# A change to a kernel

A Trainium2 kernel in Tile. Each change is traced through the code before it is run; then its result is given, and at the end why.

## The inputs

From the reference program:

~~~python
D_MODEL = 1024
BATCH = 1
SEQ = 512
DEPTH = 2
N_META = 16
MIX_WIDTH = D_MODEL
FOX_WIDTH = MIX_WIDTH // 2
RET_WIDTH = MIX_WIDTH - FOX_WIDTH
FOX_HEAD_DIM = 64
FOX_HEADS = FOX_WIDTH // FOX_HEAD_DIM
RET_HEADS = 4
RET_HEAD_DIM = RET_WIDTH // RET_HEADS
D_FF = -(-8 * D_MODEL // (3 * 256)) * 256
BLOCK_Q = 128
RET_CHUNK = 128
ROPE_BASE = 10000.0
EPS = 1e-6
FGATE_BIAS_MEAN = 3.0
RET_LOG_GAMMA = tuple(math.log(1.0 - 2.0 ** (-5 - h)) for h in range(RET_HEADS))
IN_SIZES = (FOX_WIDTH, FOX_WIDTH, FOX_WIDTH, FOX_HEADS, RET_WIDTH, RET_WIDTH, RET_WIDTH, RET_WIDTH)
IN_COLS = sum(IN_SIZES)
SPLIT_POINTS = tuple(int(v) for v in np.cumsum(IN_SIZES)[:-1])
kernel_name = "hymba_fox_retnet_hybrid"
_drawn_inputs = setup_inputs
def setup_inputs(seed: int = 0) -> dict:
    key = jax.random.key(seed)
    ks = jax.random.split(key, 12)
    f32 = jnp.float32
    x = jax.random.normal(ks[0], (BATCH, SEQ, D_MODEL), f32)
    meta_tokens = jax.random.normal(ks[1], (N_META, D_MODEL), f32)
    attn_norm = 1.0 + 0.02 * jax.random.normal(ks[2], (DEPTH, D_MODEL), f32)
    w_in = jax.random.normal(ks[3], (DEPTH, D_MODEL, IN_COLS), f32) * D_MODEL ** -0.5
    b_fgate = FGATE_BIAS_MEAN + 0.5 * jax.random.normal(ks[4], (DEPTH, FOX_HEADS), f32)
    ret_gn = 1.0 + 0.02 * jax.random.normal(ks[5], (DEPTH, RET_WIDTH), f32)
    w_out = jax.random.normal(ks[6], (DEPTH, MIX_WIDTH, D_MODEL), f32) * MIX_WIDTH ** -0.5
    ffn_norm = 1.0 + 0.02 * jax.random.normal(ks[7], (DEPTH, D_MODEL), f32)
    w_gate = jax.random.normal(ks[8], (DEPTH, D_MODEL, D_FF), f32) * D_MODEL ** -0.5
    w_up = jax.random.normal(ks[9], (DEPTH, D_MODEL, D_FF), f32) * D_MODEL ** -0.5
    w_down = jax.random.normal(ks[10], (DEPTH, D_FF, D_MODEL), f32) * D_FF ** -0.5
    final_norm = 1.0 + 0.02 * jax.random.normal(ks[11], (D_MODEL,), f32)
    return {"x": x, "meta_tokens": meta_tokens, "attn_norm": attn_norm, "w_in": w_in,
            "b_fgate": b_fgate, "ret_gn": ret_gn, "w_out": w_out, "ffn_norm": ffn_norm,
            "w_gate": w_gate, "w_up": w_up, "w_down": w_down, "final_norm": final_norm}
def setup_inputs(seed=0):
    import zlib
    import numpy as np
    out = dict(_drawn_inputs(seed))
    spreads = {}
    factors = {'ret_gn': 4.224, 'ffn_norm': 2.727, 'final_norm': 2.824}
    for name, (base, spread) in spreads.items():
        noise = np.random.default_rng([zlib.crc32(name.encode()), seed]).standard_normal(out[name].shape)
        drawn = base * np.exp(spread * noise) if base else spread * noise
        out[name] = __import__('jax').numpy.asarray(drawn.astype(out[name].dtype))
    for name, factor in factors.items():
        out[name] = (out[name] * factor).astype(out[name].dtype)
    return out
~~~

## The kernel

This version passes the check below.

~~~python
import math
from contextlib import ExitStack
import numpy as np
import concourse.bass as bass
import concourse.tile as tile
from concourse import mybir
from concourse._compat import with_exitstack
F32 = mybir.dt.float32
F32R = mybir.dt.float32r
AF = mybir.ActivationFunctionType
ALU = mybir.AluOpType
D = 1024
NK = D // 128
SEQ = 512
META = 16
T = SEQ + META
DEPTH = 2
FH = 8
FP = FH // 2
RH = 4
DFF = 2816
NF = DFF // 128
ROUNDS = ((0, 8), (8, 16), (16, 22))
EPS = 1e-6
NBLK = SEQ // 128
PAD = 128 - META
TP = PAD + T
GAMMA = tuple(1.0 - 2.0 ** (-5 - h) for h in range(RH))
NEG = -1.0e30
HALF = T // 2
@with_exitstack
def hybrid_kernel(ctx, tc, x_t, w_in, w_fl, w_out, w_gate, w_up, w_down, vecs, b_fg, rope, decay, mask, ident, out_t):
    nc = tc.nc
    const = ctx.enter_context(tc.tile_pool(name="const", bufs=1))
    state = ctx.enter_context(tc.tile_pool(name="state", bufs=1))
    wp = ctx.enter_context(tc.tile_pool(name="wp", bufs=2))
    att = ctx.enter_context(tc.tile_pool(name="att", bufs=1))
    tmp = ctx.enter_context(tc.tile_pool(name="tmp", bufs=2))
    psd = ctx.enter_context(tc.tile_pool(name="psd", bufs=2, space=bass.MemoryType.PSUM))
    psa = ctx.enter_context(tc.tile_pool(name="psa", bufs=4, space=bass.MemoryType.PSUM))
    h = [state.tile([128, T], F32, name=f"h{k}") for k in range(NK)]
    idt = const.tile([128, 128], F32, name="idt")
    nc.gpsimd.dma_start(idt, ident)
    msk = const.tile([128, 128], F32, name="msk")
    nc.gpsimd.dma_start(msk, mask)
    vec = const.tile([128, vecs.shape[1]], F32, name="vec")
    nc.sync.dma_start(vec, vecs)
    bfg = const.tile([FH, DEPTH], F32, name="bfg")
    nc.gpsimd.dma_start(bfg, b_fg)
    ones = const.tile([128, 128], F32R, name="ones")
    nc.vector.memset(ones.bitcast(F32), 1.0)
    epsc = const.tile([128, 1], F32, name="epsc")
    nc.vector.memset(epsc, EPS)
    onec = const.tile([128, 1], F32, name="onec")
    nc.vector.memset(onec, 1.0)
    p_tiles = [state.tile([128, TP], F32, name=f"p{i}") for i in range(4)]
    pm_tiles = [state.tile([META, 128], F32, name=f"pm{i}") for i in range(2)]
    vt_tiles = [state.tile([128, TP], F32, name=f"vt{i}") for i in range(1)]
    for t in vt_tiles + pm_tiles + p_tiles:
        nc.vector.memset(t, 0.0)
    rot = {"p": 0, "pm": 0, "vt": 0}
    def take(lst, key):
        t = lst[rot[key] % len(lst)]
        rot[key] += 1
        return t
    def sv(t, real, p0=0, p1=128):
        if real:
            return t[p0:p1, META:T]
        return t[p0:p1, 0:T].rearrange("p (a b) -> p a b", a=2)
    def pv(ps, real, p0=0, p1=128):
        if real:
            return ps[p0:p1, 0, 0:SEQ]
        return ps[p0:p1, :, 0:HALF]
    def pieces(real):
        if real:
            return [(META, T)]
        return [(0, HALF), (HALF, T)]
    def vcol(c):
        return vec[:, c:c + 1]
    def split(hi, lo, src):
        nc.scalar.copy(hi, src)
        nc.vector.tensor_sub(lo, src, hi.bitcast(F32))
    jobs = []
    def fetch(j):
        job = jobs[j]
        if "raw" not in job:
            n = job["src"].shape[1]
            job["raw"] = wp.tile([128, NK, 128], F32, name="raw", tag="raw", bufs=3)
            for c0 in range(0, n, 4 if j == 0 else n):
                c1 = min(n, c0 + (4 if j == 0 else n))
                nc.sync.dma_start(job["raw"][:, c0:c1], job["src"][:, c0:c1])
    def convert(j):
        if j >= len(jobs) or "w" in jobs[j]:
            return
        job = jobs[j]
        fetch(j)
        n = job["src"].shape[1]
        hi = wp.tile([128, NK, 128], F32R, name="whi", tag="whi")
        lo = wp.tile([128, NK, 128], F32R, name="wlo", tag="wlo")
        sub = nc.gpsimd.tensor_sub if job["pool"] else nc.vector.tensor_sub
        for c0 in range(0, n, 4):
            c1 = min(n, c0 + 4)
            nc.scalar.copy(hi[:, c0:c1], job["raw"][:, c0:c1])
            sub(lo[:, c0:c1], job["raw"][:, c0:c1], hi[:, c0:c1].bitcast(F32))
        job["w"] = (hi, lo)
    def dense_steps(src, parts, pool=False, banks=False):
        j = len(jobs)
        jobs.append({"src": src, "pool": pool})
        def chunk(k0, k, n, xs, cols, ps, done):
            def go():
                convert(j)
                if k + k0 == 0:
                    convert(j + 1)
                if k == 0:
                    t = [psum_a() for _ in cols] if banks else psum()
                    ps.append(t)
                    ps.append(t if banks else [t[:, b] for b in range(2)])
                hi, lo = jobs[j]["w"]
                xh, xl = xs(k)
                for i, (w, x) in enumerate(((hi, xh), (hi, xl), (lo, xh))):
                    for b, (c0, c1) in enumerate(cols):
                        nc.tensor.matmul(ps[1][b][:, 0:c1 - c0], w[:, k0 + k, :], x[:, c0:c1],
                                         start=(k == 0 and i == 0), stop=(k == n - 1 and i == 2))
                if k == n - 1:
                    done(ps[0])
            return go
        steps = []
        for k0, xs, n, cols, done in parts:
            ps = []
            steps += [chunk(k0, k, n, xs, cols, ps, done) for k in range(n)]
        return steps
    def run(steps):
        for f in steps:
            f()
    def spread(steps, a, b):
        d = (b - a) / max(len(steps) - 1, 1)
        return [(a + i * d, f) for i, f in enumerate(steps)]
    def merge(base, *placed):
        todo = sorted((p for group in placed for p in group), key=lambda p: p[0])
        out = []
        for i, f in enumerate(base):
            while todo and todo[0][0] <= i:
                out.append(todo.pop(0)[1])
            out.append(f)
        return out + [f for _, f in todo]
    def psum():
        return psd.tile([128, 2, 512], F32, name="psd", tag="psd")
    def psum_a():
        return psa.tile([128, 512], F32, name="psa", tag="psa")
    tags = {"tq": ("w", 5), "xsw": ("w", 5), "sq": ("w", 5), "sd": ("w", 5), "ol": ("w", 5), "z": ("w", 5),
            "z2": ("w", 5), "sqh": ("w", 5), "sql": ("w", 5), "r": ("w", 5),
            "mixt": ("mixt", 1), "vr": ("vr", 1), "d": ("d", 2), "sg": ("sg", 1), "R": ("R", 1), "nwt": ("nwt", 1), "ss": ("nwt", 1)}
    def tt(name, dt=F32):
        tag, bufs = tags[name]
        return tmp.tile([128, T], dt, name=name, tag=tag, bufs=bufs)
    def at(tag, dt=F32R, shape=(128, T), bufs=None):
        return att.tile(list(shape), dt, name=tag, tag=tag, bufs=bufs)
    def col_parts(src, cols):
        c_all = slice(cols[0][0], cols[-1][1])
        sh = tt("sqh", F32R)
        sl = tt("sql", F32R)
        split(sh[:, c_all], sl[:, c_all], src[:, c_all])
        return sh, sl
    def col_rstd(parts, n, cols, rname):
        c_all = slice(cols[0][0], cols[-1][1])
        views = [psum_a()[:, 0:c1 - c0] for c0, c1 in cols]
        for i, s in enumerate(parts):
            for v, (c0, c1) in zip(views, cols):
                nc.tensor.matmul(v, ones, s[:, c0:c1], start=(i == 0), stop=(i == 1))
        r = tt(rname)
        a = tt("nwt")
        for v, (c0, c1) in zip(views, cols):
            nc.scalar.activation(r[:, c0:c1], v, AF.Ln, bias=epsc, scale=1.0 / n)
        nc.scalar.activation(r[:, c_all], r[:, c_all], AF.Exp, scale=-0.5)
        nc.vector.tensor_mul(a[:, c_all], r[:, c_all], r[:, c_all])
        for v, (c0, c1) in zip(views, cols):
            nc.vector.scalar_tensor_tensor(a[:, c0:c1], v, n * EPS, a[:, c0:c1], ALU.add, ALU.mult)
        nc.vector.scalar_tensor_tensor(r[:, c_all], a[:, c_all], 3.0 * n, r[:, c_all], ALU.subtract, ALU.mult)
        return r
    RSC = -1.0 / (2.0 * D)
    FULL = ((0, HALF), (HALF, T))
    REAL = ((META, T),)
    def scale_split(st, gcol, cols):
        c = slice(cols[0][0], cols[-1][1])
        st["x"] = []
        for k in range(NK):
            xh = state.tile([128, T], F32R, name=f"xh{k}", tag=f"xh{k}")
            xl = state.tile([128, T], F32R, name=f"xl{k}", tag=f"xl{k}")
            g = vcol(gcol + k)
            nc.scalar.activation(xh[:, c], h[k][:, c], AF.Copy, scale=g)
            nc.vector.scalar_tensor_tensor(xl[:, c], h[k][:, c], g, xh[:, c].bitcast(F32),
                                           ALU.mult, ALU.subtract)
            st["x"].append((xh, xl))
    def squares(st, cols):
        c = slice(cols[0][0], cols[-1][1])
        acc = tt("ss")
        for k in range(NK):
            if k == 0:
                nc.scalar.activation(acc[:, c], h[0][:, c], AF.Square)
            else:
                sq = tt("sq")
                nc.scalar.activation(sq[:, c], h[k][:, c], AF.Square)
                nc.vector.tensor_add(acc[:, c], acc[:, c], sq[:, c])
        st["parts"] = col_parts(acc, cols)
    def rstd(st, cols, rname="R"):
        st["R"] = col_rstd(st["parts"], D, cols, rname)
    FTAGS = [(f"mxh{i}", f"mxl{i}") for i in range(4)] + [("qs0", "qs1"), ("kh0", "kh1"), ("kl0", "kl1"),
                                                          ("rqh", "rql")]
    def f_tile(i):
        return at(FTAGS[i][0]), at(FTAGS[i][1])
    V_ATTN, V_FFN, V_FIN, V_GN = 0, 2 * NK, 4 * NK, 5 * NK
    ROWS = ((0, 64), (64, 128))
    def forget_gates(l, st):
        wfr = wp.tile([128, NK, FH], F32, name="wfr", tag="wfr", bufs=1)
        nc.sync.dma_start(wfr, w_fl[l])
        wf = at("pth", shape=(128, NK, 128))
        nc.gpsimd.memset(wf.bitcast(F32), 0.0)
        split(wf[:, :, 0:FH], wf[:, :, 32:32 + FH], wfr)
        psf = [psum_a() for _ in FULL]
        for i in range(2 * NK):
            k, part = i // 2, i % 2
            for ps, (c0, c1) in zip(psf, FULL):
                nc.tensor.matmul(ps[:, 0:c1 - c0], wf[:, k, :], st["x"][k][part][:, c0:c1],
                                 start=(i == 0), stop=(i == 2 * NK - 1))
        z = tt("z")[0:FH]
        z2 = tt("z2")[0:FH]
        for ps, (c0, c1) in zip(psf, FULL):
            nc.scalar.copy(z2[:, c0:c1], ps[32:32 + FH, 0:c1 - c0])
            nc.vector.tensor_add(z[:, c0:c1], ps[0:FH, 0:c1 - c0], z2[:, c0:c1])
        st["z"] = z
    def forget_sums(l, st):
        z = st["z"]
        z2 = tt("z2")[0:FH]
        nbfg = tmp.tile([FH, 1], F32, name="nbfg", tag="nbfg")
        nc.vector.tensor_scalar_mul(nbfg, bfg[:, l:l + 1], -1.0)
        nc.vector.scalar_tensor_tensor(z, z, RSC, st["R"][0:FH, :], ALU.mult, ALU.mult)
        nc.scalar.activation(z2, z, AF.Abs, bias=bfg[:, l:l + 1])
        nc.scalar.activation(z2, z2, AF.Exp, scale=-1.0)
        nc.scalar.activation(z2, z2, AF.Ln, bias=onec[0:FH])
        nc.scalar.activation(z, z, AF.Relu, scale=-1.0, bias=nbfg)
        nc.vector.tensor_add(z, z, z2)
        nc.vector.tensor_tensor_scan(z2, z, z, 0.0, ALU.add, ALU.max)
        st["cdr"] = tc.dram_tile([FH, T], F32, name=f"cdr{l}")
        nc.sync.dma_start(st["cdr"], z2)
    def silu(t, last=False):
        nc.scalar.activation(t, t, AF.Silu)
        if last:
            tc.keep_in_program_order(nc.scalar.preload_act_table_set("natural_log_exp_and_others"))
    def transpose_into(src, offs, parts=128, width=128):
        out = []
        for j0 in range(0, len(offs), 4):
            grp = offs[j0:j0 + 4]
            ps = psum_a()
            for j, o in enumerate(grp):
                nc.tensor.transpose(ps[:, 128 * j:128 * j + parts], src[:, o:o + width], idt[0:parts, 0:parts])
            out.append((j0, len(grp), ps[:, 0:128 * len(grp)].rearrange("p (j q) -> p j q", j=len(grp))))
        return out
    def fox_dense(l, g, ly, real, st):
        QC = REAL if real else FULL
        def q_done(ps):
            tq = tt("tq")
            nc.vector.scalar_tensor_tensor(sv(tq, real), pv(ps, real), RSC / 8.0, sv(ly["R"], real), ALU.mult, ALU.mult)
            st["q"] = []
            for s in range(2):
                t = at(f"qs{s}")
                a0, a1 = ROWS[s]
                b0, b1 = ROWS[1 - s]
                nc.scalar.copy(sv(t, real, a0, a1), sv(tq, real, a0, a1))
                nc.vector.tensor_sub(sv(t, real, b0, b1), sv(tq, real, a0, a1), sv(t, real, a0, a1).bitcast(F32))
                st["q"].append(t)
        def k_done(ps):
            tk = tt("tq")
            nc.vector.scalar_tensor_tensor(sv(tk, False), pv(ps, False), RSC, sv(ly["R"], False), ALU.mult, ALU.mult)
            st["k"] = []
            for s in range(2):
                kh = at(f"kh{s}")
                kl = at(f"kl{s}")
                a0, a1 = ROWS[s]
                for b0, b1 in (ROWS[s], ROWS[1 - s]):
                    nc.scalar.copy(kh[b0:b1, :], tk[a0:a1, :])
                    nc.vector.tensor_sub(kl[b0:b1, :], tk[a0:a1, :], kh[a0:a1, :].bitcast(F32))
                st["k"].append((kh, kl))
        def v_done(ps):
            vt = take(vt_tiles, "vt")
            for t, (c0, c1) in zip(ps, FULL):
                nc.vector.scalar_tensor_tensor(vt[:, PAD + c0:PAD + c1], t[:, 0:c1 - c0], RSC, ly["R"][:, c0:c1],
                                               ALU.mult, ALU.mult)
            st["vt"] = vt
        return [dense_steps(w_in[l, 3 * g + i], [(0, lambda k: ly["x"][k], NK, c, f)], l + g > 0 or i == 2, i == 2)
                for i, (c, f) in enumerate(((QC, q_done), (FULL, k_done), (FULL, v_done)))]
    def fox_steps(g, st, ly, real):
        blocks = list(range(0 if real else -1, NBLK))
        todo = [(s, b) for s in range(2) for b in blocks]
        info = {}
        def values():
            st["v"] = [at(f"vv{s}", shape=(128, 5, 128)) for s in range(2)]
            for j0, n, p3 in transpose_into(st["vt"], [128 * j for j in range(5)]):
                for s in range(2):
                    v = st["v"][s][:, j0:j0 + n]
                    a0, a1 = ROWS[s]
                    b0, b1 = ROWS[1 - s]
                    nc.scalar.copy(v[:, :, a0:a1], p3[:, :, a0:a1])
                    nc.vector.tensor_sub(v[:, :, b0:b1], p3[:, :, a0:a1], v[:, :, a0:a1].bitcast(F32))
            st["mt"] = tt("mixt")
        def span(b):
            nq = META if b < 0 else 128
            nk = META if b < 0 else META + 128 * (b + 1)
            return nq, nk, (0 if b < 0 else META + 128 * b)
        def scores(s, b):
            nq, nk, q0 = span(b)
            if b == blocks[0]:
                bc = at("bc", F32, bufs=2)
                hd = 2 * g + s
                nc.sync.dma_start(bc, ly["cdr"][hd:hd + 1, :].partition_broadcast(128))
                st["bc"] = bc
            bc = st["bc"]
            segs = FULL if nk == T else ((0, nk),)
            pt = take(pm_tiles, "pm") if b < 0 else take(p_tiles, "p")
            mins = []
            for c0, c1 in segs:
                sc = psum_a()
                for i, kk in enumerate(st["k"][s]):
                    nc.tensor.matmul(sc[:, 0:c1 - c0], st["q"][s][:, q0:q0 + 128], kk[:, c0:c1],
                                     start=(i == 0), stop=(i == 1))
                if c1 == nk:
                    diag = sc[0:nq, c1 - c0 - nq:c1 - c0]
                    nc.vector.tensor_add(diag, diag, msk[0:nq, 0:nq])
                nm = tmp.tile([128, 1], F32, name="nmax", tag="nmax", bufs=6)
                nc.vector.tensor_tensor_reduce(pt[:, PAD + c0:PAD + c1], sc[0:nq, 0:c1 - c0], bc[0:nq, c0:c1],
                                               -1.0, 3.0e38, ALU.add, ALU.min, nm[0:nq])
                mins.append(nm)
            nmax = mins[0]
            if len(mins) > 1:
                nc.vector.tensor_tensor(nmax, mins[0], mins[1], ALU.min)
            rsum = tmp.tile([128, 1], F32, name="rsum", tag="rsum", bufs=4)
            pr = pt[:, PAD:PAD + nk]
            nc.scalar.activation(pr, pr, AF.Exp, bias=nmax[0:nq], scale=-1.0, accum_out=rsum[0:nq])
            nc.vector.reciprocal(rsum[0:nq], rsum[0:nq])
            nc.vector.tensor_scalar_mul(pr, pr, rsum[0:nq])
            info[s, b] = pt
        def turn(s, b):
            nq, nk, q0 = span(b)
            if b == blocks[0]:
                st["pt"] = (at("pth", shape=(128, 5, T)), at("ptl", shape=(128, 5, T)))
            pth, ptl = st["pt"]
            for j0, n, p3 in transpose_into(info[s, b], [128 * j for j in range(b + 2)], nq):
                split(pth[:, j0:j0 + n, q0:q0 + nq], ptl[:, j0:j0 + n, q0:q0 + nq], p3[:, :, 0:nq])
        def product(s):
            mt, v, pt = st["mt"], st["v"][s], st["pt"]
            a0, a1 = ROWS[s]
            b0, b1 = ROWS[1 - s]
            ol = tt("ol")
            if not real:
                po = psum_a()
                for i, pp in enumerate(pt):
                    nc.tensor.matmul(po[:, 0:META], v[:, 0, :], pp[:, 0, 0:META], start=(i == 0), stop=(i == 1))
                nc.scalar.copy(ol[a0:a1, 0:META], po[b0:b1, 0:META])
                nc.vector.tensor_add(mt[a0:a1, 0:META], po[a0:a1, 0:META], ol[a0:a1, 0:META])
            po = psum_a()
            for j in range(5):
                c0 = max(0, 128 * (j - 1))
                for i, pp in enumerate(pt):
                    nc.tensor.matmul(po[:, c0:SEQ], v[:, j, :], pp[:, j, META + c0:T],
                                     start=(j == 0 and i == 0), stop=(j == 4 and i == 1))
            nc.scalar.copy(ol[a0:a1, META:T], po[b0:b1, :])
            nc.vector.tensor_add(mt[a0:a1, META:T], po[a0:a1, :], ol[a0:a1, META:T])
            if s == 1:
                mh, ml = f_tile(2 * (g % 2))
                split(sv(mh, real), sv(ml, real), sv(mt, real))
                st["mix"] = (mh, ml)
        steps = []
        n = len(todo)
        lag = 3
        for i in range(n + lag):
            if i < n:
                steps.append(lambda a=todo[i]: scores(*a))
            if i == 1:
                steps.append(values)
            if i >= lag:
                s, b = todo[i - lag]
                if s == 1 and b == blocks[0]:
                    steps.append(lambda: product(0))
                steps.append(lambda a=(s, b): turn(*a))
        steps.append(lambda: product(1))
        cut = len(steps) - lag - 1
        return steps[:cut], steps[cut:]
    KOFF = (0, 128, 256, 384, T - 128)
    def ret_dense(l, hd, ly, real, st, which):
        QC = REAL if real else FULL
        def rope_done(nm, rl):
            def go(ps):
                xsw = tt("xsw")
                nc.scalar.copy(sv(xsw, rl, 0, 64), pv(ps, rl, 64, 128))
                nc.scalar.copy(sv(xsw, rl, 64, 128), pv(ps, rl, 0, 64))
                nc.vector.tensor_mul(sv(xsw, rl), sv(xsw, rl), sv(ly["sr"], rl))
                t1 = tt("tq")
                nc.vector.tensor_mul(sv(t1, rl), pv(ps, rl), sv(ly["cr"], rl))
                nc.vector.tensor_add(sv(t1, rl), sv(t1, rl), sv(xsw, rl))
                th = at(nm + "h")
                tl = at(nm + "l")
                split(sv(th, rl), sv(tl, rl), sv(t1, rl))
                st[nm] = (th, tl)
            return go
        def v_done(ps):
            vr = tt("vr")
            nc.vector.scalar_tensor_tensor(sv(vr, False), pv(ps, False), RSC, sv(ly["R"], False), ALU.mult, ALU.mult)
            st["vr"] = vr
        def g_done(ps):
            sg = tt("sg")
            nc.vector.scalar_tensor_tensor(sv(sg, real), pv(ps, real), RSC, sv(ly["R"], real), ALU.mult, ALU.mult)
            silu(sv(sg, real), True)
            st["sg"] = sg
        base = 3 * FP + 4 * hd
        job = {"q": (0, QC, rope_done("rq", real)), "k": (1, FULL, rope_done("rk", False)),
               "v": (2, FULL, v_done), "g": (3, QC, g_done)}
        return sum([dense_steps(w_in[l, base + job[c][0]], [(0, lambda k: ly["x"][k], NK, job[c][1], job[c][2])], True)
                    for c in which], [])
    def ret_steps(l, hd, st, real):
        QC = REAL if real else FULL
        qlo = META if real else 0
        kept = {}
        def values():
            vh = at("rvh", shape=(128, 5, 128))
            vl = at("rvl", shape=(128, 5, 128))
            vc = at("vc", F32, shape=(128, 5, 128))
            mean = tmp.tile([128, 5, 1], F32, name="mean", tag="mean")
            for j0, n, p3 in transpose_into(st["vr"], KOFF):
                mn = mean[:, j0:j0 + n]
                nc.vector.tensor_reduce(mn, p3, axis=mybir.AxisListType.X, op=ALU.add)
                nc.vector.tensor_scalar_mul(mn, mn, 1.0 / 128.0)
                nc.vector.tensor_sub(vc[:, j0:j0 + n], p3, mn.to_broadcast([128, n, 128]))
            split(vh, vl, vc)
            st["rv"] = (vh, vl)
        def q_start(j):
            return max(qlo, KOFF[j] if j < 4 else SEQ)
        def scores(grp):
            if grp[0] == 0:
                dec = at("dec", F32, (128, T + META), 1)
                nc.gpsimd.dma_start(dec, decay[hd])
                st["dec"] = dec
            dec = st["dec"]
            (qh, ql), (kh, kl) = st["rq"], st["rk"]
            sd = tt("sd")
            used = 0
            ps = None
            reads = []
            for j in grp:
                q0 = q_start(j)
                d0 = T if j == 4 else q0 - KOFF[j]
                n = T - q0
                for c0, c1 in (((0, HALF), (HALF, n)) if n > 512 else ((0, n),)):
                    if ps is None or n > 512:
                        ps = psum_a()
                    off = used if len(grp) > 1 else 0
                    sc = ps[:, off:off + c1 - c0]
                    ko = KOFF[j]
                    for i, (a, b) in enumerate(((kh, qh), (kh, ql), (kl, qh))):
                        nc.tensor.matmul(sc, a[:, ko:ko + 128], b[:, q0 + c0:q0 + c1], start=(i == 0), stop=(i == 2))
                    reads.append((slice(used + c0, used + c1), sc, slice(d0 + c0, d0 + c1)))
                kept[j] = (used, grp[0])
                used += n
            for o, sc, dd in reads:
                nc.vector.tensor_mul(sd[:, o], sc, dec[:, dd])
            sh = at("rsh", bufs=2)
            sl = at("rsl", bufs=2)
            split(sh[:, 0:used], sl[:, 0:used], sd[:, 0:used])
            kept["t", grp[0]] = (sh, sl)
        def product(grp):
            vh, vl = st["rv"]
            if grp[0] == 0:
                st["po"] = psum_a()
                st["d"] = tt("d")
            po, d = st["po"], st["d"]
            for j in grp:
                used, g0 = kept[j]
                sh, sl = kept["t", g0]
                q0 = q_start(j)
                qa = max(q0, META)
                for i, (a, b) in enumerate(((vh, sh), (vh, sl), (vl, sh))):
                    nc.tensor.matmul(po[:, qa - META:SEQ], a[:, j, :], b[:, used + qa - q0:used + T - q0],
                                     start=(j == 0 and i == 0), stop=(j == 4 and i == 2))
                if j == 0 and not real:
                    pm = psum_a()
                    for i, (a, b) in enumerate(((vh, sh), (vh, sl), (vl, sh))):
                        nc.tensor.matmul(pm[:, 0:META], a[:, 0, :], b[:, 0:META], start=(i == 0), stop=(i == 2))
                    nc.scalar.copy(d[:, 0:META], pm[:, 0:META])
                if j == 4:
                    nc.scalar.copy(d[:, META:T], po)
                    sq = tt("sq")
                    nc.scalar.activation(sv(sq, real), sv(d, real), AF.Square)
                    st["parts"] = col_parts(sq, QC)
        def head_norm():
            d = st["d"]
            r = col_rstd(st["parts"], 128, QC, "r")
            gn = tmp.tile([128, 1], F32, name="gn", tag="gn")
            nc.vector.tensor_scalar_mul(gn, vcol(V_GN + l * RH + hd), -1.0 / 256.0)
            nc.vector.scalar_tensor_tensor(sv(d, real), sv(d, real), gn, sv(r, real), ALU.mult, ALU.mult)
        def gate():
            d, sg = st["d"], st["sg"]
            nc.vector.tensor_mul(sv(d, real), sv(d, real), sv(sg, real))
            mh, ml = f_tile(2 * (hd % 2) + 1)
            split(sv(mh, real), sv(ml, real), sv(d, real))
            st["mix"] = (mh, ml)
        G = ((0,), (1,), (2, 3, 4))
        return [values] + [lambda g=g: scores(g) for g in G] + [lambda g=g: product(g) for g in G] + [head_norm, gate]
    def add_h(m, real):
        def go(ps):
            nc.vector.tensor_add(sv(h[m], real), pv(ps, real), sv(h[m], real))
        return go
    def out_proj(l, rnd, mix, real):
        cols = REAL if real else FULL
        xs = lambda k: mix[k]["mix"]
        return sum([dense_steps(w_out[l, rnd, m2], [(4 * s, xs, 4, cols, add_h(2 * m2 + s, real)) for s in range(2)],
                                True) for m2 in range(NK // 2)], [])
    def ffn(l, st, real, last):
        QC = REAL if real else FULL
        xs = lambda k: st["x"][k]
        sgs, acts = {}, {}
        def g_done(f):
            def go(ps):
                sg = tt("sg")
                nc.vector.scalar_tensor_tensor(sv(sg, real), pv(ps, real), RSC, sv(st["R"], real), ALU.mult, ALU.mult)
                silu(sv(sg, real), f == NF - 1)
                sgs[f] = sg
            return go
        def u_done(f, f0):
            def go(ps):
                u = tt("tq")
                nc.vector.scalar_tensor_tensor(sv(u, real), pv(ps, real), RSC, sv(st["R"], real), ALU.mult, ALU.mult)
                nc.vector.tensor_mul(sv(u, real), sv(u, real), sv(sgs[f], real))
                fh, fl = f_tile(f - f0)
                split(sv(fh, real), sv(fl, real), sv(u, real))
                acts[f] = (fh, fl)
            return go
        def add_part(m, c0, c1):
            def go(ps):
                nc.vector.tensor_add(h[m][:, c0:c1], ps[:, 0, 0:c1 - c0], h[m][:, c0:c1])
            return go
        steps = []
        for f0, f1 in ROUNDS:
            for f in range(f0, f1):
                steps += dense_steps(w_gate[l, f], [(0, xs, NK, QC, g_done(f))])
                steps += dense_steps(w_up[l, f], [(0, xs, NK, QC, u_done(f, f0))])
            act = lambda k, f0=f0: acts[f0 + k]
            down = [w_down[l, m, :, f0:f1] for m in range(NK)]
            if last and f1 == NF:
                halves = ((META, META + SEQ // 2), (META + SEQ // 2, T))
                n = f1 - f0
                rnd = []
                for c0, c1 in halves:
                    for m in range(NK):
                        rnd += dense_steps(down[m], [(0, act, n, ((c0, c1),), add_part(m, c0, c1))], m % 2 == 0)
                first = rnd[:2 * n]
                rnd[:2 * n] = first[:n - 1] + first[n:2 * n - 1] + [first[n - 1], first[2 * n - 1]]
                fin = [{}, {}]
                places = []
                for i, late in ((0, 8), (1, 0)):
                    def sums(i=i):
                        squares(fin[i], halves[i:i + 1])
                    def out(i=i):
                        scaled(fin[i], *halves[i])
                        final(fin[i], *halves[i])
                    end = (i + 1) * NK * n
                    places += [(end, sums), (end + late, out)]
                steps += merge(rnd, places)
            else:
                for m in range(NK):
                    steps += dense_steps(down[m], [(0, act, f1 - f0, QC, add_h(m, real))])
        return steps
    gf = const.tile([128, NK], F32, name="gf")
    nc.vector.tensor_scalar_mul(gf, vec[:, V_FIN:V_FIN + NK], RSC)
    def final(st, c0, c1):
        rstd(st, ((c0, c1),), "r")
        for k in range(NK):
            y = st["y"][k][:, c0:c1]
            mul = nc.gpsimd.tensor_mul if k % 3 == 2 else nc.vector.tensor_mul
            mul(y, y, st["R"][:, c0:c1])
            eng = nc.sync if k % 2 else nc.scalar
            eng.dma_start(out_t[k, :, c0 - META:c1 - META], y)
    def scaled(st, c0, c1):
        st["y"] = []
        for k in range(NK):
            y = state.tile([128, T], F32, name=f"y{k}", tag=f"xh{k}")
            nc.scalar.activation(y[:, c0:c1], h[k][:, c0:c1], AF.Copy, scale=gf[:, k:k + 1])
            st["y"].append(y)
    def layer(l):
        real = l == DEPTH - 1
        QC = REAL if real else FULL
        ly, ff = {}, {}
        fox = [{} for _ in range(FP)]
        ret = [{} for _ in range(RH)]
        def ropes():
            for i, n in enumerate(("cr", "sr")):
                t = at(n, F32)
                nc.gpsimd.dma_start(t, rope[i])
                nc.vector.scalar_tensor_tensor(t, t, RSC, ly["R"], ALU.mult, ALU.mult)
                ly[n] = t
        def fd(g):
            return fox_dense(l, g, ly, real, fox[g])
        def rd(hd, which):
            return ret_dense(l, hd, ly, real, ret[hd], which)
        mixes = [[fox[0], ret[0], fox[1], ret[1]], [fox[2], ret[2], fox[3], ret[3]]]
        fs = [fox_steps(g, fox[g], ly, real) for g in range(FP)]
        rs = [ret_steps(l, hd, ret[hd], real) for hd in range(RH)]
        plan = []
        def start():
            if l == 0:
                fetch(0)
                for k in range(NK):
                    nc.sync.dma_start(h[k], x_t[k])
                    if k == 0:
                        fetch(1)
            scale_split(ly, V_ATTN + l * NK, FULL)
            squares(ly, FULL)
        def start_ffn():
            scale_split(ff, V_FFN + l * NK, QC)
            squares(ff, QC)
        q, k, v = fd(0)
        qk = [f for pair in zip(q, k) for f in pair]
        stats = [lambda: rstd(ly, FULL)]
        gates = [lambda: forget_gates(l, ly)]
        sums = [lambda: forget_sums(l, ly)]
        plan = [start]
        if l == 0:
            plan += qk[:-2] + gates + stats + sums + qk[-2:]
        else:
            plan += qk[:6] + stats + gates + sums + qk[6:]
        plan += v + [ropes]
        def ret_places(hd, at_values, at_scores, at_norm, at_gate):
            f = rs[hd]
            return ([(at_values, f[0])] + spread(f[1:4], at_scores, at_scores + 4) +
                    spread(f[4:7], max(at_scores, at_values - 4) + 5, max(at_scores, at_values - 4) + 9) + [(at_norm, f[7]), (at_gate, f[8])])
        for g in range(2):
            main, rest = fs[g]
            plan += merge(rd(g, "vqkg") + sum(fd(g + 1), []),
                          spread(main, 8 if g == 0 else 1, 31), spread(rest, 33, 39),
                          ret_places(g, 13, 33.5, 47.5, 48))
        main, rest = fs[2]
        op = out_proj(l, 0, mixes[0], real)
        op[:8] = op[0:3] + op[4:7] + [op[3], op[7]]
        plan += merge(op + sum(fd(3), []), spread(main, 1, 31), spread(rest, 33, 39))
        main, rest = fs[3]
        base = rd(2, "qkv") + rd(3, "qkv") + rd(2, "g") + rd(3, "g")
        op = out_proj(l, 1, mixes[1], real)
        base += op[0:3] + op[4:7]
        plan += merge(base, spread(main, 1, 46), spread(rest, 48, 56),
                      ret_places(2, 27, 22, 37, 57), ret_places(3, 51.5, 45.5, 61, 64.5))
        plan += [op[3], op[7]] + op[8:]
        up = ffn(l, ff, real, real)
        plan += [start_ffn] + up[:7] + [lambda: rstd(ff, QC)] + up[7:]
        return plan
    plan = [f for l in range(DEPTH) for f in layer(l)]
    nc.scalar.preload_act_table_set("natural_log_exp_and_others")
    with tc.manual_schedule(engines={mybir.EngineType.PE}):
        run(plan)
def _tables():
    inv = (np.float32(10000.0) ** (-np.arange(0, 128, 2, dtype=np.float32) / np.float32(128))).astype(np.float32)
    ang = np.arange(T, dtype=np.float32)[None, :] * inv[:, None]
    cos, sin = np.cos(ang), np.sin(ang)
    rope = np.stack([np.concatenate([cos, cos], 0), np.concatenate([-sin, sin], 0)]).astype(np.float32)
    decay = np.zeros((RH, 128, T + META), np.float64)
    k = np.arange(128)[:, None]
    q = np.arange(T)[None, :]
    for hd in range(RH):
        lg = math.log(GAMMA[hd])
        decay[hd, :, :T] = np.where(q >= k, np.exp(np.maximum(q - k, 0) * lg), 0.0)
        kk = T - 128 + k
        qq = SEQ + np.arange(META)[None, :]
        decay[hd, :, T:] = np.where((qq >= kk) & (kk >= SEQ), np.exp(np.maximum(qq - kk, 0) * lg), 0.0)
    decay = (decay * 128.0 ** -0.5).astype(np.float32)
    mask = np.where(np.arange(128)[None, :] <= np.arange(128)[:, None], 0.0, NEG).astype(np.float32)
    return rope, decay, mask, np.eye(128, dtype=np.float32)
def kernel(x, meta_tokens, attn_norm, w_in, b_fgate, ret_gn, w_out, ffn_norm, w_gate, w_up, w_down, final_norm):
    import concourse.bacc as bacc
    from concourse.bass_utils import run_bass_kernel_spmd
    a = {n: np.asarray(v) for n, v in locals().items()
         if n in ("x", "meta_tokens", "attn_norm", "w_in", "b_fgate", "ret_gn", "w_out", "ffn_norm",
                  "w_gate", "w_up", "w_down", "final_norm")}
    x_t = np.concatenate([a["meta_tokens"], a["x"][0]], 0).T.reshape(NK, 128, T)
    wi = a["w_in"]
    cols = []
    for p in range(FP):
        for o in (0, 512, 1024):
            cols.append(np.arange(o + 128 * p, o + 128 * p + 128))
    for hd in range(RH):
        for o in (1544, 2056, 2568, 3080):
            cols.append(np.arange(o + 128 * hd, o + 128 * hd + 128))
    cols = np.concatenate(cols)
    def tiles(w):
        n = w.shape[2] // 128
        return w.reshape(DEPTH, w.shape[1] // 128, 128, n, 128).transpose(0, 3, 2, 1, 4)
    def col(v):
        return v.reshape(-1, 128).T
    rope, decay, mask, ident = _tables()
    order = [0, 4, 1, 5, 2, 6, 3, 7]
    wo = a["w_out"].reshape(DEPTH, 8, 128, D)[:, order].reshape(DEPTH, 2, 4, 128, 4, 2, 128).transpose(0, 1, 4, 3, 5, 2, 6).reshape(DEPTH, 2, 4, 128, 8, 128)
    ins = {
        "x_t": x_t,
        "w_in": tiles(wi[:, :, cols]),
        "w_fl": wi[:, :, 1536:1544].reshape(DEPTH, NK, 128, FH).transpose(0, 2, 1, 3),
        "w_out": wo,
        "w_gate": tiles(a["w_gate"]),
        "w_up": tiles(a["w_up"]),
        "w_down": tiles(a["w_down"]),
        "vecs": np.concatenate([col(a["attn_norm"]), col(a["ffn_norm"]), col(a["final_norm"]), col(a["ret_gn"])], 1),
        "b_fg": a["b_fgate"].T,
        "rope": rope,
        "decay": decay,
        "mask": mask,
        "ident": ident,
    }
    nc = bacc.Bacc("TRN2", target_bir_lowering=False, num_devices=1)
    arrays, args = {}, []
    for n, v in ins.items():
        v = np.ascontiguousarray(v)
        arrays[n] = v
        args.append(nc.dram_tensor(n, v.shape, mybir.dt.from_np(v.dtype), kind="ExternalInput").ap())
    args.append(nc.dram_tensor("out_t", (NK, 128, SEQ), F32, kind="ExternalOutput").ap())
    with tile.TileContext(nc) as tc:
        hybrid_kernel(tc, *args)
    r = run_bass_kernel_spmd(nc, [arrays], core_ids=[0])
    o = r.results[0]["out_t"]
    return np.ascontiguousarray(o.reshape(D, SEQ).T).reshape(1, SEQ, D)
~~~

## The check

Each version is built for the chip and then run in the instruction-level simulator with its race detector on. The run must end, and the outputs must be finite and agree with the reference within bounds. A version can fail by a data race, a semaphore race, a deadlock, NaN or inf, wrong values, a read of memory that it has not written, or a refusal by the build. The simulator fills memory that was never written with NaN and refuses most reads of bytes that still belong to an earlier tile. Tile gives a tile its slot at its first write; tiles of one tag take their slots in the order in which the code first writes them, while other ready work may be reordered; a deadlock over slots is found when the kernel is built. The race detector takes semaphore waits and drains, with what follows from them, as order. Queue order serves between TensorE's matmuls and transposes, except in the row-tile case below; on another engine it does not order a compute instruction's write after an earlier compute instruction's read, whatever the distance. It also counts as data races, when nothing orders them, two engines on one PSUM bank and 32-partition quadrant, reads included; two matmuls from different row tiles of one tiling mode into one bank and quadrant; and two Pool instructions in which different Q7 cores both read or both write the same 16 partitions, the cores being counted from each operand's start partition. A wait on an engine's compute instruction covers its earlier compute instructions. Most reads of SBUF or PSUM bytes last written under another tensor's name are refused, padding included.

## Change 1, to the kernel above

~~~diff
--- before.py
+++ after.py
@@ -89,28 +89,30 @@
             for c0 in range(0, n, 4 if j == 0 else n):
                 c1 = min(n, c0 + (4 if j == 0 else n))
                 nc.sync.dma_start(job["raw"][:, c0:c1], job["src"][:, c0:c1])
-    def convert(j):
-        if j >= len(jobs) or "w" in jobs[j]:
+    def convert(j, upto=NK):
+        if j >= len(jobs):
             return
         job = jobs[j]
         fetch(j)
         n = job["src"].shape[1]
-        hi = wp.tile([128, NK, 128], F32R, name="whi", tag="whi")
-        lo = wp.tile([128, NK, 128], F32R, name="wlo", tag="wlo")
+        if "w" not in job:
+            job["w"] = (wp.tile([128, NK, 128], F32R, name="whi", tag="whi"),
+                        wp.tile([128, NK, 128], F32R, name="wlo", tag="wlo"))
+            job["split"] = 0
+        hi, lo = job["w"]
         sub = nc.gpsimd.tensor_sub if job["pool"] else nc.vector.tensor_sub
-        for c0 in range(0, n, 4):
+        while job["split"] < min(n, upto):
+            c0 = job["split"]
             c1 = min(n, c0 + 4)
             nc.scalar.copy(hi[:, c0:c1], job["raw"][:, c0:c1])
             sub(lo[:, c0:c1], job["raw"][:, c0:c1], hi[:, c0:c1].bitcast(F32))
-        job["w"] = (hi, lo)
-    def dense_steps(src, parts, pool=False, banks=False):
+            job["split"] = c1
+    def dense_steps(src, parts, pool=False, banks=False, ahead=(1, 4)):
         j = len(jobs)
         jobs.append({"src": src, "pool": pool})
         def chunk(k0, k, n, xs, cols, ps, done):
             def go():
                 convert(j)
-                if k + k0 == 0:
-                    convert(j + 1)
                 if k == 0:
                     t = [psum_a() for _ in cols] if banks else psum()
                     ps.append(t)
@@ -123,6 +125,9 @@
                                          start=(k == 0 and i == 0), stop=(k == n - 1 and i == 2))
                 if k == n - 1:
                     done(ps[0])
+                for half, at_step in enumerate(ahead):
+                    if k0 + k == at_step:
+                        convert(j + 1, 4 * half + 4)
             return go
         steps = []
         for k0, xs, n, cols, done in parts:
@@ -147,8 +152,8 @@
         return psd.tile([128, 2, 512], F32, name="psd", tag="psd")
     def psum_a():
         return psa.tile([128, 512], F32, name="psa", tag="psa")
-    tags = {"tq": ("w", 5), "xsw": ("w", 5), "sq": ("w", 5), "sd": ("w", 5), "ol": ("w", 5), "z": ("w", 5),
-            "z2": ("w", 5), "sqh": ("w", 5), "sql": ("w", 5), "r": ("w", 5),
+    tags = {"tq": ("w", 4), "xsw": ("w", 4), "sq": ("w", 4), "sd": ("w", 4), "ol": ("w", 4), "z": ("w", 4),
+            "z2": ("w", 4), "sqh": ("sqh", 1), "sql": ("sql", 1), "r": ("w", 4),
             "mixt": ("mixt", 1), "vr": ("vr", 1), "d": ("d", 2), "sg": ("sg", 1), "R": ("R", 1), "nwt": ("nwt", 1), "ss": ("nwt", 1)}
     def tt(name, dt=F32):
         tag, bufs = tags[name]
@@ -286,7 +291,9 @@
                 nc.vector.scalar_tensor_tensor(vt[:, PAD + c0:PAD + c1], t[:, 0:c1 - c0], RSC, ly["R"][:, c0:c1],
                                                ALU.mult, ALU.mult)
             st["vt"] = vt
-        return [dense_steps(w_in[l, 3 * g + i], [(0, lambda k: ly["x"][k], NK, c, f)], l + g > 0 or i == 2, i == 2)
+        first = l + g == 0
+        return [dense_steps(w_in[l, 3 * g + i], [(0, lambda k: ly["x"][k], NK, c, f)], not first or i == 2, i == 2,
+                            ((), (7, 7))[i] if first and i < 2 else (1, 4))
                 for i, (c, f) in enumerate(((QC, q_done), (FULL, k_done), (FULL, v_done)))]
     def fox_steps(g, st, ly, real):
         blocks = list(range(0 if real else -1, NBLK))
@@ -317,6 +324,7 @@
             segs = FULL if nk == T else ((0, nk),)
             pt = take(pm_tiles, "pm") if b < 0 else take(p_tiles, "p")
             mins = []
+            normalise()
             for c0, c1 in segs:
                 sc = psum_a()
                 for i, kk in enumerate(st["k"][s]):
@@ -335,14 +343,20 @@
             rsum = tmp.tile([128, 1], F32, name="rsum", tag="rsum", bufs=4)
             pr = pt[:, PAD:PAD + nk]
             nc.scalar.activation(pr, pr, AF.Exp, bias=nmax[0:nq], scale=-1.0, accum_out=rsum[0:nq])
-            nc.vector.reciprocal(rsum[0:nq], rsum[0:nq])
-            nc.vector.tensor_scalar_mul(pr, pr, rsum[0:nq])
             info[s, b] = pt
+            info["open"] = (pr, rsum[0:nq])
+        def normalise():
+            if "open" in info:
+                pr, rs = info.pop("open")
+                nc.vector.reciprocal(rs, rs)
+                nc.vector.tensor_scalar_mul(pr, pr, rs)
         def turn(s, b):
             nq, nk, q0 = span(b)
             if b == blocks[0]:
                 st["pt"] = (at("pth", shape=(128, 5, T)), at("ptl", shape=(128, 5, T)))
             pth, ptl = st["pt"]
+            if (s, b) == todo[-2]:
+                normalise()
             for j0, n, p3 in transpose_into(info[s, b], [128 * j for j in range(b + 2)], nq):
                 split(pth[:, j0:j0 + n, q0:q0 + nq], ptl[:, j0:j0 + n, q0:q0 + nq], p3[:, :, 0:nq])
         def product(s):
@@ -422,14 +436,16 @@
         def values():
             vh = at("rvh", shape=(128, 5, 128))
             vl = at("rvl", shape=(128, 5, 128))
-            vc = at("vc", F32, shape=(128, 5, 128))
             mean = tmp.tile([128, 5, 1], F32, name="mean", tag="mean")
             for j0, n, p3 in transpose_into(st["vr"], KOFF):
                 mn = mean[:, j0:j0 + n]
                 nc.vector.tensor_reduce(mn, p3, axis=mybir.AxisListType.X, op=ALU.add)
-                nc.vector.tensor_scalar_mul(mn, mn, 1.0 / 128.0)
-                nc.vector.tensor_sub(vc[:, j0:j0 + n], p3, mn.to_broadcast([128, n, 128]))
-            split(vh, vl, vc)
+                nc.vector.tensor_scalar_mul(mn, mn, -1.0 / 128.0)
+                for j in range(n):
+                    nc.scalar.activation(vh[:, j0 + j], p3[:, j], AF.Identity, bias=mn[:, j])
+                for j in range(n):
+                    nc.vector.scalar_tensor_tensor(vl[:, j0 + j], p3[:, j], mn[:, j], vh[:, j0 + j].bitcast(F32),
+                                                   ALU.add, ALU.subtract)
             st["rv"] = (vh, vl)
         def q_start(j):
             return max(qlo, KOFF[j] if j < 4 else SEQ)
@@ -624,7 +640,7 @@
         if l == 0:
             plan += qk[:-2] + gates + stats + sums + qk[-2:]
         else:
-            plan += qk[:6] + stats + gates + sums + qk[6:]
+            plan += q[:7] + stats + q[7:] + gates + sums + k
         plan += v + [ropes]
         def ret_places(hd, at_values, at_scores, at_norm, at_gate):
             f = rs[hd]
@@ -651,7 +667,7 @@
         return plan
     plan = [f for l in range(DEPTH) for f in layer(l)]
     nc.scalar.preload_act_table_set("natural_log_exp_and_others")
-    with tc.manual_schedule(engines={mybir.EngineType.PE}):
+    with tc.manual_schedule(engines={mybir.EngineType.PE, mybir.EngineType.DVE, mybir.EngineType.Activation}):
         run(plan)
 def _tables():
     inv = (np.float32(10000.0) ** (-np.arange(0, 128, 2, dtype=np.float32) / np.float32(128))).astype(np.float32)
~~~

### Trace

1. The hunks in the diff's order.
 - `convert(j, upto)` becomes resumable in pieces of 4 (`whi`/`wlo`, 2 slots; `raw`, 3).
 - `dense_steps` gains `ahead=(1, 4)`, and the look-ahead moves after the matmuls.
 - `tags`: `w` goes from 5 to 4 slots; `sqh` and `sql` get one slot each.
 - `fox_dense` gives the q of layer 0's first pair `()` and its k `(7, 7)`.
 - The fox softmax division is postponed into `normalise()` (`rsum`, `p` tiles).
 - `ret_steps.values` drops `vc` and writes `vh` on ScalarE and `vl` on VectorE, straight from PSUM.
 - Layer 1's first steps become `q[:7] + stats + q[7:] + gates + sums + k`.
 - `manual_schedule` now names PE, DVE and Activation.

2. Resumable convert. With n=8, step 1 of job j splits 0..4 of j+1 and step 4 splits 4..8. With n=6, `c1 = min(n, c0 + 4)` gives 4..6. The leading `convert(j)` finishes any remainder before a read. Layer 0's first pair: q fetches nothing ahead. k step 0 runs `convert(1)` in full. k step 7 runs `convert(2, 4)` and `convert(2, 8)`, after q step 7 in `qk[-2:]`, so job 0's slot is free. Every half is written before it is read.

3. The swapped pair in the last round, n=6: A0..A4, B0..B4, A5, B5. B1 calls `convert(C, 4)`, whose `whi` needs A's slot, still read by A5. Does ScalarE's fixed order close a cycle? ScalarE stops at C's copy. PE runs B2..B4 on B's weights, split at A1 and A4, and then A5 on activations emitted earlier. None of these needs a later ScalarE instruction. PE frees A, so there is no cycle here.

4. Slots of `w`. Within a step at most a few are live (xsw and tq; z and z2; r alone). Across steps only `z` lives, from `gates` to `sums`. Four suffice. `sqh`/`sql` are held from `col_parts` to `col_rstd`. Head 2 holds them from its last product (32) to 37, and head 3 from 56.5 to 61. The final halves hold them from 48 to 56 and from 96. No two overlap.

5. Space. The `w` group plus sqh/sql goes from 5 to 6 tiles of 528*4 = 2112 bytes, so +2112. `vc` removes 5*128*4 = 2560. The net is -448 bytes, so SBUF shrinks.

6. Postponed division. `scores(i)` first normalises i-1, and the lag is 3, so `turn(i-3)` reads a tile normalised in `scores(i-2)`. At the end, `turn(todo[-2])` calls `normalise()`, which covers the last tile before `turn(todo[-1])`. The four p tiles return after `turn(i-4)`. Values are unchanged.

7. New `values` arithmetic. `mn` = -sum/128, shape [128, n, 1], and `mn[:, j]` is [128,1]. `vh` = p3 + mn rounded, and `vl` = (p3 + mn) - vh, the old numbers. VectorE has one PSUM tensor input, p3; the pointer scalar and `vh` are in SBUF. ScalarE and VectorE both read one bank within one tensor, and Tile serialises such pairs by bank. The operands are legal.

8. Layer 1 order. `rstd` precedes q step 7, whose `q_done` reads `ly["R"]`. `z` is written by gates before sums. Nothing is read unset.

9. Fixed ScalarE and VectorE order. Does every first write find a slot that can be freed without a later instruction of its own queue? The psum_a live count stays at most 4: `po` is 1, scores 2, transposes 2. The tag to test is `rsh`/`rsl`: `sh = at("rsh", bufs=2)`. Three groups, (0,), (1,) and (2,3,4), each take one, and group 0's is freed only by `product((0,))`.

10. Heads 0 and 1: `ret_places(g, 13, 33.5, ...)`. Values are at 13, scores at 33.5, 35.5 and 37.5, and products from 38.5. The third scores step makes ScalarE wait in `split(sh[:, 0:used], ...)` for product 0. Between them PE has base step 38, q step 6 of the next pair, whose weights were split at steps 1 and 4 (33 and 36). `vh` was written at 13. PE reaches product 0 and frees the slot. This place survives.

11. Head 2: `ret_places(2, 27, 22, 37, 57)`. Scores come at 22, 24 and 26. Values come at 27. Products start at max(22, 23)+5 = 28, then 30 and 32. In ScalarE's order:
 - at 22: copy into rsh tile of group 0 (slot a);
 - at 24: copy into rsh tile of group 1 (slot b);
 - at 26: copy into rsh tile of group (2,3,4), with no free slot. It needs slot a, whose last readers are the matmuls of `product((0,))`;
 - at 27: `nc.scalar.activation(vh[:, j0 + j], p3[:, j], AF.Identity, ...)`.

12. The product reads `a[:, j, :]` with a = `vh` from `st["rv"]`, written by that ScalarE activation at 27. So the copy at 26 waits for product 0, product 0 waits for the activation at 27, and that activation stands behind the copy on the same ordered queue. Can an earlier slot serve? Heads 0 and 1 freed theirs, but groups 0 and 1 of head 2 already hold both. Does another tile supply `vh`? No, `rvh` of head 2 has only this writer. The cycle is closed in both layers.

13. Why the code before the diff avoids it: only PE was manual, so ScalarE's work at 27, ready once the transposes ran, could be placed ahead of the blocked copy. PE's order is no obstacle, because the score matmuls and the transposes write only psum_a. With Activation in the manual set that freedom is gone.

14. Head 3: `ret_places(3, 51.5, 45.5, ...)`. Scores are at 45.5, 47.5 and 49.5, values at 51.5, and products from 52.5. The same cycle stands again.

15. Weighing. Arithmetic, space, weight slots and the postponed division hold. The `rsh` cycle depends only on program order and two slots, so it is certain, and it should be found over slots when the kernel is built, before any simulated value exists. The forecast is a deadlock, met first in layer 0 at retention head 2.

Verdict before the run: it deadlocks (chance of passing: 5 in 100).

### Result

The version deadlocked.

~~~text
DeadlockException: Deadlock detected!
Tile cr_8433 (needed by I-8434, InstDMACopy from kernel.py::611) is waiting for a slot of tag 'cr' (without tag= or offset=, a tile's tag is its name) of pool 'att' (bufs=1); all of that tag's slots are held by cr_464.
Tile sr_8436 (needed by I-8437, InstDMACopy from kernel.py::611) is waiting for a slot of tag 'sr' (without tag= or offset=, a tile's tag is its name) of pool 'att' (bufs=1); all of that tag's slots are held by sr_467.
Tile raw_3539 (needed by I-3540, InstDMACopy from kernel.py::91) is waiting for a slot of tag 'raw' (without tag= or offset=, a tile's tag is its name) of pool 'wp' (bufs=3); all of that tag's slots are held by raw_3128, raw_3294, raw_3426.
Tile rsh_3158 (needed by I-3160, InstTensorCopy from kernel.py::81) is waiting for a slot of tag 'rsh' (without tag= or offset=, a tile's tag is its name) of pool 'att' (bufs=2); all of that tag's slots are held by rsh_3081, rsh_3111.
Tile dec_8854 (needed by I-8855, InstDMACopy from kernel.py::455) is waiting for a slot of tag 'dec' (without tag= or offset=, a tile's tag is its name) of pool 'att' (bufs=1); all of that tag's slots are held by dec_3474.
If the tiles on a line above must be live at the same time, raise bufs= for their tag or give some of them another tag.
  line 735, in kernel: with tile.TileContext(nc) as tc:
~~~

## Trying a fix

Steps 11 and 12 found this: `rsh_3158`, waiting behind `rsh_3081` and `rsh_3111`, is head 2's third scores group. Step 14's head 3 has the same slip. Each `values` must precede its third `scores` yet follow `v_done`; moving both costs no SBUF, unlike a third `rsh`/`rsl` slot.

~~~diff
--- before.py
+++ after.py
@@ -661,5 +661,5 @@
         base += op[0:3] + op[4:7]
         plan += merge(base, spread(main, 1, 46), spread(rest, 48, 56),
-                      ret_places(2, 27, 22, 37, 57), ret_places(3, 51.5, 45.5, 61, 64.5))
+                      ret_places(2, 25, 22, 37, 57), ret_places(3, 48.5, 45.5, 61, 64.5))
         plan += [op[3], op[7]] + op[8:]
         up = ffn(l, ff, real, real)
~~~

Values at 25 and 48.5 follow `v_done` in base steps 23 and 47 and precede third scores at 26 and 49.5. Products start at 27 and 50.5, so PE can free group 0. Before them PE meets at most one fox scores step, which fits the four `psum_a` slots. `sqh` lifetimes, 31 to 37 and 54.5 to 61, stay apart. A hidden slot cycle elsewhere, or a race the build stopped short of, is the remaining risk; passing is likelier. Chance of passing: 77 in 100.

The patched version passed the check.

The pass confirms that values at 25 and 48.5, ahead of third scores at 26 and 49.5, remove the cycle in both layers, and that no hidden slot cycle or race follows in the check; the patched version was not run on a chip. It cures the fault without undoing the change. The third copy may still wait on ScalarE for product 0. Moving the third scores behind product 0 is another place to mend. Neither head's move was run alone.

## Why change 1 failed

Rule: with Activation in `manual_schedule`, ScalarE work keeps program order (code), and a third tile of a two-slot tag waits for a release (message). Whatever brings that release may then need nothing that ScalarE does later.

Before the change only PE was fixed, so ScalarE's `vh` work could go ahead of the blocked copy.

VectorE, fixed by the same line, carries the cycle too. Its third `rsl` subtraction waits for the blocked copy and stands ahead of the `tensor_reduce` and the `vl` writes in `values`, which product 0 also needs. Taking Activation alone out of the set would therefore leave a cycle.

The build stops while the instructions are being ordered, so no program exists and nothing reaches a chip.

The trace in hindsight. Steps 11 and 12 decided it, and they hold.

Step 10 is false at "whose weights were split at steps 1 and 4 (33 and 36)". Base steps 33 and 36 are steps 1 and 4 of that q job and split the following k job. The q job's own weights were split at 25 and 28, during the g job. Its conclusion on heads 0 and 1 stands.

Step 9's "The psum_a live count stays at most 4" lists users that add to 5 without saying which of them are live together. Step 13's "ready once the transposes ran" is incomplete for the code before the diff: there `split(vh, vl, vc)` also waited for VectorE to write `vc`. Its conclusion stands. The cycles at head 3 (step 14) and in layer 1 were not shown by a run of their own; the patched version orders both heads safely in both layers.

To carry over. When a change adds an engine to `manual_schedule`, walk that engine's program order for each tag with few slots. Check that whatever frees the oldest slot needs nothing written later on the same engine, here `vh` behind the third `rsh` copy.
